# A change to a kernel

A Trainium2 kernel in raw Bass. Each change is traced through the code before it is run; then its result is given, and at the end why.

## The inputs

From the reference program:

~~~python
D_MODEL = 1024
BATCH = 1
SEQ = 256
DEPTH = 2
DEC_BATCH = 8
DEC_SEQ = 8
PAST_LEN = 2048
PAGE_SIZE = 128
N_META = 16
MIX_WIDTH = D_MODEL
POOL_WIDTH = MIX_WIDTH // 2
CONV_WIDTH = MIX_WIDTH - POOL_WIDTH
POOL_WINDOWS = (2, 4, 8, 16)
N_POOL_GROUPS = len(POOL_WINDOWS)
POOL_GROUP = POOL_WIDTH // N_POOL_GROUPS
POOL_BUF = max(POOL_WINDOWS) - 1
CONV_KERNEL = 31
CONV_BUF = CONV_KERNEL - 1
IN_COLS = POOL_WIDTH + 2 * CONV_WIDTH
D_FF = ((8 * D_MODEL // 3 + 255) // 256) * 256
N_EXPERTS = 8
TOP_K = 2
EXPERT_FF = 7 * D_MODEL // 2
N_DENSE = (DEPTH + 1) // 2
N_MOE = DEPTH // 2
RMS_EPS = 1e-6
LN_EPS = 1e-5
kernel_name = 'hybrid_pool_conformer_conv_decoder_step'
_drawn_inputs = setup_inputs
def setup_inputs(seed: int = 0) -> dict:
    key = jax.random.key(seed)
    ks = jax.random.split(key, 24)
    f32 = jnp.float32
    def nrm(k, shape, scale):
        return jax.random.normal(k, shape, f32) * scale
    return {
        'x_prompt': nrm(ks[0], (BATCH, SEQ, D_MODEL), 1.0),
        'x_sample': nrm(ks[1], (DEC_BATCH, DEC_SEQ, D_MODEL), 1.0),
        'state_pool': nrm(ks[2], (DEPTH, DEC_BATCH, POOL_BUF, POOL_WIDTH), 1.0),
        'state_conv': nrm(ks[3], (DEPTH, DEC_BATCH, CONV_BUF, CONV_WIDTH), 0.5),
        'meta_tokens': nrm(ks[4], (N_META, D_MODEL), 1.0),
        'norm1_g': 1.0 + nrm(ks[5], (DEPTH, D_MODEL), 0.02),
        'w_in': nrm(ks[6], (DEPTH, D_MODEL, IN_COLS), D_MODEL ** -0.5),
        'pool_w': nrm(ks[7], (DEPTH, N_POOL_GROUPS, POOL_GROUP, POOL_GROUP), POOL_GROUP ** -0.5),
        'pool_scale': 1.0 + nrm(ks[8], (DEPTH, POOL_WIDTH), 0.02),
        'conv_dw_w': nrm(ks[9], (DEPTH, CONV_KERNEL, CONV_WIDTH), CONV_KERNEL ** -0.5),
        'conv_dw_b': nrm(ks[10], (DEPTH, CONV_WIDTH), 0.02),
        'conv_ln_g': 1.0 + nrm(ks[11], (DEPTH, CONV_WIDTH), 0.02),
        'conv_ln_b': nrm(ks[12], (DEPTH, CONV_WIDTH), 0.02),
        'conv_pw_w': nrm(ks[13], (DEPTH, CONV_WIDTH, CONV_WIDTH), CONV_WIDTH ** -0.5),
        'w_out': nrm(ks[14], (DEPTH, MIX_WIDTH, D_MODEL), MIX_WIDTH ** -0.5),
        'norm2_g': 1.0 + nrm(ks[15], (DEPTH, D_MODEL), 0.02),
        'ffn_w_gate': nrm(ks[16], (N_DENSE, D_MODEL, D_FF), D_MODEL ** -0.5),
        'ffn_w_up': nrm(ks[17], (N_DENSE, D_MODEL, D_FF), D_MODEL ** -0.5),
        'ffn_w_down': nrm(ks[18], (N_DENSE, D_FF, D_MODEL), D_FF ** -0.5),
        'router_w': nrm(ks[19], (N_MOE, D_MODEL, N_EXPERTS), D_MODEL ** -0.5),
        'moe_w_gate': nrm(ks[20], (N_MOE, N_EXPERTS, D_MODEL, EXPERT_FF), D_MODEL ** -0.5),
        'moe_w_up': nrm(ks[21], (N_MOE, N_EXPERTS, D_MODEL, EXPERT_FF), D_MODEL ** -0.5),
        'moe_w_down': nrm(ks[22], (N_MOE, N_EXPERTS, EXPERT_FF, D_MODEL), EXPERT_FF ** -0.5),
        'final_norm_g': 1.0 + nrm(ks[23], (D_MODEL,), 0.02),
    }
def setup_inputs(seed=0):
    import zlib
    import numpy as np
    out = dict(_drawn_inputs(seed))
    spreads = {}
    factors = {}
    for name, (base, spread) in spreads.items():
        noise = np.random.default_rng([zlib.crc32(name.encode()), seed]).standard_normal(out[name].shape)
        drawn = base * np.exp(spread * noise) if base else spread * noise
        out[name] = jnp.asarray(drawn.astype(out[name].dtype))
    for name, factor in factors.items():
        out[name] = (out[name] * factor).astype(out[name].dtype)
    return out
~~~

## The kernel

This version passes the check below. Parts that the changes do not touch are left out, as marked.

~~~python
import math
from contextlib import ExitStack
import concourse.bass as bass
from concourse import mybir
F32 = mybir.dt.float32
F32R = mybir.dt.float32r
I32 = mybir.dt.int32
U32 = mybir.dt.uint32
ALU = mybir.AluOpType
ACT = mybir.ActivationFunctionType
AX = mybir.AxisListType
ds = bass.ds
P = 128
MM_BANKS = 6
RAW = 6
# ... lines 16 to 18 left out
def hybrid_trunk(nc, x_prompt, x_sample, state_pool, state_conv, meta_tokens, norm1_g, w_in, pool_w,
# ... lines 20 to 22 left out
    D = x_prompt.shape[2]
    SEQ, META = x_prompt.shape[1], meta_tokens.shape[0]
    DB, DS = x_sample.shape[0], x_sample.shape[1]
    L = w_in.shape[0]
    PW = state_pool.shape[3]
    CW = state_conv.shape[3]
    PB, CB = state_pool.shape[2], state_conv.shape[2]
    TAPS = conv_dw_w.shape[1]
# ... lines 31 to 33 left out
    KD = D // P
    TP = META + SEQ
    T = TP + DB * DS
    TT = T // 3
    KC = CW // P
    NG = PW // P
    NFT = FF // P
    WINDOWS = [2 << g for g in range(NG)]
    assert (L, KD, KC, NG, T % 3) == (2, 8, 4, 4, 0) and TT <= P
    PSEG, CSEG = PB + TP, CB + TP
# ... lines 44 to 49 stand in the diff
    Y_ORDER = (1, 0, 2, 3)
    DIAG_TAPS = SLOT // P
    VAR_AT = ((0, 1, 2), (1, 1, 5))
    WARM = (12, 10)
    PE_TAPS = (TAPS,) * len(PE_TILES)
    DIAG_PARTS = [[(0, DIAG_TAPS), (DIAG_TAPS, n)] for n in PE_TAPS]
    N_DIAG = 2 * len(PE_TILES)
    W_AT, D_AT = (0, 1, 2, 5, 6, 11), (3, 4, 7, 8, 9, 10)
    S_POOL_W, S_PW, S_OUT = 12, 13, 14
    ACT_DIAG = (0, 1, 5)
    MIX_SLOTS = 12 + N_DIAG
    DOWN_PARTS = [[6, 6, 5, 5], [6, 6, 5, 5], [8, 8, 6], [8, 8, 6]]
    FFN_BASE = MIX_SLOTS
    N_GU = 2 * (FF // 256)
    DOWN_BASE = FFN_BASE + N_GU
    MIX_BASE = [0, DOWN_BASE + sum(len(x) for x in DOWN_PARTS)]
    MOE_BASE = MIX_BASE[1] + MIX_SLOTS
# ... lines 67 to 80 left out
    GROUP = {}
# ... lines 82 to 109 left out
    with ExitStack() as ctx:
        def sem(name):
            return ctx.enter_context(nc.semaphore(name))
        def sb(name, shape, dt=F32, at=ctx):
            return at.enter_context(nc.sbuf_tensor(name, shape, dt))
# ... lines 115 to 119 left out
        ones = sb("ones", [P, P])
        before = sb("before", [P, P])
# ... lines 122 to 129 left out
        NG1, NG2, PSC, DWB, LNG, LNB = (0, KD), (16, KD), (32, NG), (40, KC), (48, KC), (56, KC)
        def col(l, which, k):
            c = which[0] + l * which[1] + k
            return params[:, c:c + 1]
        def tap(l, c, j):
            at = 64 + (l * KC + c) * TAPS + j
            return params[:, at:at + 1]
# ... lines 137 to 139 left out
        x_hi = sb("x_hi", [P, KD, T], F32R, dense)
        x_lo = sb("x_lo", [P, KD, T], F32R, dense)
# ... lines 142 to 147 left out
        y_pool = sb("y_pool", [P, NG, T], F32, mixer)
        m_hi = sb("m_hi", [P, KD, T], F32R, mixer)
        m_lo = sb("m_lo", [P, KD, T], F32R, mixer)
        pool_ext = sb("pool_ext", [P, NG, PEXT], F32, mixer)
        conv_ext = sb("conv_ext", [P, KC, CEXT], F32, mixer)
# ... lines 153 to 156 left out
        e_hi = m_hi[:, KC:, :].rearrange("p k t -> p (k t)")[:, 0:3 * CSEG].rearrange("p (c t) -> p c t", c=3)
        e_lo = m_lo[:, KC:, :].rearrange("p k t -> p (k t)")[:, 0:3 * CSEG].rearrange("p (c t) -> p c t", c=3)
# ... lines 159 to 163 left out
        first = ExitStack()
# ... lines 165 to 223 left out
        ps = ctx.enter_context(nc.psum_tensor("ps", [P, 8, 512], F32))
        SUM_BANK, TOKEN_SUMS = ps[:, 6, 0:T], ps[0:TT, 7, 0:3]
# ... lines 226 to 228 left out
        CONV_SUM = ps[:, 7, P:P + TP]
# ... lines 230 to 232 left out
        mm_done, evac = sem("mm_done"), sem("evac")
# ... lines 234 to 240 left out
        pooled, pooled_hi, pooled_lo = sem("pooled"), sem("pooled_hi"), sem("pooled_lo")
# ... lines 242 to 246 left out
        ln_centred, ln_sq = sem("ln_centred"), sem("ln_sq")
        ln_scaled, ln_act, ln_lo = sem("ln_scaled"), sem("ln_act"), sem("ln_lo")
# ... lines 249 to 290 left out
        def store_tiles(eng, half):
            cols = slice(D // 2 * half, D // 2 * (half + 1))
# ... lines 293 to 338 left out
        def pooled_at(g):
            k, hi, lo = (4 + g, x_hi, x_lo) if g in POOL_ORDER[2:] else (g - 2, m_hi, m_lo)
            return hi[:, k, :], lo[:, k, :]
# ... lines 342 to 391 left out
        def split_hi_dense(act, n):
            r, hi, lo = parts(n, slot_size(n))
            if is_diag(n):
# ... lines 395 to 402 left out
                for j in range(taps):
                    at = (l * KC + c) * TAPS + a + j
                    if k in ACT_DIAG:
                        nc.scalar.activation(hi[:, j * P:(j + 1) * P], ident[:], ACT.Copy,
                                             scale=tap_hi[:, at:at + 1].bitcast(F32)).then_inc(diag_hi_act, 1)
# ... lines 408 to 414 left out
        def split_lo_dense(dve, n):
            r, hi, lo = parts(n, slot_size(n))
# ... lines 417 to 437 left out
        def split_lo_pass(dve, p, i):
            r, hi, lo = parts(MOE_BASE + i)
# ... lines 440 to 443 left out
        def _(sp):
# ... lines 445 to 449 left out
            for n, (src, nk, ncol) in enumerate(SLOTS):
# ... lines 451 to 454 left out
                dst = raw[:, n % RAW, 0:nk * ncol].rearrange("p (k n) -> p k n", k=nk)
# ... lines 456 to 462 left out
                if FFN_BASE + RAW <= n <= FFN_BASE + RAW + CHUNKS:
                    c = n - FFN_BASE - RAW
                    for dst in ([xg_chunks[c]] if c < CHUNKS else []) + [obuf_chunks[c]]:
                        sp.dma_start(dst.rearrange("p (k n) -> p k n", k=KD),
                                     ones[:].unsqueeze(1).broadcast_to([P, KD, P])).then_inc(filled, 16)
            def load_expert(p, e):
                for j in range(NJ):
# ... lines 470 to 473 left out
                    for i, w, half, jj in todo:
# ... lines 475 to 477 left out
                        if w is moe_w_down:
                            src = we[:, (4 * jj + 2 * half) * P:(4 * jj + 2 * half + 2) * P, :]
                            src = src.rearrange("a (k p) n -> p (a k) n", p=P)
                            dst = raw_slot(n).rearrange("p (k n) -> p k n", k=2)
                        else:
                            src = we[:, 4 * half * P:4 * (half + 1) * P, 512 * jj:512 * (jj + 1)]
                            src = src.rearrange("a (k p) n -> p (a k) n", p=P)
                            dst = raw_slot(n).rearrange("p (k n) -> p k n", k=4)
                        sp.dma_start(dst, src).then_inc(landed[n % RAW], 16)
# ... lines 487 to 513 left out
        def _(pool):
            step = [0]
            def link(ins):
                step[0] += 1
                ins.then_inc(pool_step, 1)
                pool.wait_ge(pool_step, step[0])
# ... lines 520 to 544 left out
            def mixer_layer(l):
# ... lines 546 to 554 left out
                    squares(2 * l)
                else:
                    pool.wait_ge(evac, GROUP[("x", KD - 1)] + 1)
# ... lines 558 to 563 stand in the diff
                    src, shift = pool_ext[:, g, :], 1
                    for s in range(g + 1):
                        dst = win_sum[:, s % 2, :]
                        lo = 2 * shift - 1
                        link(nc.gpsimd.tensor_tensor(dst[:, lo:PEXT], src[:, lo:PEXT],
                                                     src[:, lo - shift:PEXT - shift], ALU.add))
                        src, shift = dst, 2 * shift
                    mean, win = win_sum[:, (g + 1) % 2, :], WINDOWS[g]
                    link(nc.gpsimd.tensor_scalar(mean[:, PB:PEXT], src[:, PB:PEXT], 1.0 / win, 0.0,
                                                 ALU.mult, ALU.add))
                    link(nc.gpsimd.tensor_tensor(mean[:, PB:PB + win - 1], src[:, PB:PB + win - 1],
# ... lines 575 to 590 left out
                else:
                    pool.wait_ge(mm_done, GROUP[("pool", 1, POOL_ORDER[-1])] + 1)
# ... lines 593 to 595 left out
                for i, (dst, rows) in enumerate(state_dsts(l)):
                    pool.wait_ge(evac, GROUP[("state", l, i)] + 1)
                    pool.dma_start(dst, state_io[0:rows, i, :]).then_inc(state_stored, 16)
# ... lines 599 to 658 left out
            pool.dma_start(last_bc, last_row.rearrange("(a t) -> a t", a=1).broadcast_to([P, T])).then_inc(last_landed, 16)
# ... lines 660 to 677 left out
        def split_hi_gu(act, i, s):
            r, hi, _ = parts(FFN_BASE + s)
            act.wait_ge(landed[(FFN_BASE + s) % RAW], i * 16 + loads(FFN_BASE + s))
            act.wait_ge(mm_done, i * 12 + (GU0 + 2 * (s - SPLIT + 1)))
            nc.scalar.activation(hi, r, ACT.Copy).then_inc(hi_done, 1)
        def split_lo_gu(dve, i, s):
            r, hi, lo = parts(FFN_BASE + s)
            dve.wait_ge(hi_done, i * 6 + (FFN_BASE + s + 1))
            nc.vector.tensor_tensor(lo, r, hi.bitcast(F32), ALU.subtract).then_inc(lo_done, 1)
        @block.scalar
        def _(act):
            split_to, split_at = splitter(act, split_hi_dense)
            step = [0]
            for (at, n), w in ((NG1, norm1_g), (NG2, norm2_g), (PSC, pool_scale), (DWB, conv_dw_b),
                               (LNG, conv_ln_g), (LNB, conv_ln_b)):
# ... lines 693 to 695 left out
            def x_hi_parts(i, l, which, ks=range(KD)):
                for k in ks:
                    if k == 0:
                        act.wait_ge(evac, max(h_group(i, 0), GROUP[("params",)] + 1))
                    act.wait_ge(evac, h_group(i, k))
# ... lines 701 to 707 stand in the diff
                        flat = dump[0:TT].rearrange("p k t -> p (k t)")[:, 0:D]
                        nc.scalar.activation(flat, x_tok[:, t, :], ACT.Square, accum_out=nt[0:TT, t, 3:4]
                                             ).then_inc(x_sq_done, 1)
                    act.dma_start(rw[:], router_w[0].rearrange("(k p) e -> p k e", p=P)).then_inc(rw_landed, 16)
                    act.wait_ge(taps_read, 1)
                    nc.scalar.activation(tap_hi[:], params[:, 64:], ACT.Copy).then_inc(tap_hi_done, 1)
                split_to(b + W_AT[2])
                split_to(b + D_AT[0])
                def past_rows():
                    act.wait_ge(evac, GROUP[("past_pool", l)])
                    act.wait_ge(mm_done, GROUP[("past_pool", l)] + 1)
                    nc.scalar.activation(
                        pool_ext[:, :, PSEG:PEXT].rearrange("p g (b t) -> p g b t", b=DB)[:, :, :, 0:PB],
                        ps[:, GROUP[("past_pool", l)] % MM_BANKS, 0:NG * DB * PB].rearrange(
                            "p (g b t) -> p g b t", g=NG, b=DB), ACT.Copy).then_inc(evac, 1)
                    for i in (0, 1):
                        act.wait_ge(mm_done, GROUP[("past_conv", l, i)] + 1)
                        nc.scalar.activation(
                            conv_ext[:, 2 * i:2 * i + 2, CSEG:CEXT].rearrange("p g (b t) -> p g b t", b=DB)[:, :, :, 0:CB],
                            ps[:, GROUP[("past_conv", l, i)] % MM_BANKS, 0:2 * DB * CB].rearrange(
                                "p (g b t) -> p g b t", g=2, b=DB), ACT.Copy).then_inc(evac, 1)
# ... lines 729 to 735 stand in the diff
                def gated(half):
                    for i in (0, 1):
                        c = 2 * half + i
                        act.wait_ge(z_scaled, KC * l + c + 1)
                        nc.scalar.activation(z[:, 2 + i, :], z[:, 2 + i, :], ACT.Tanh, scale=0.5
                                             ).then_inc(tanh_done, 1)
                    act.wait_ge(ext_zero, l + 1)
                    for q, c in enumerate(PE_TILES):
                        if c // 2 == half:
                            act.wait_ge(v_done, 8 * l + 2 * c + 1)
                            nc.scalar.activation(e_hi[:, q, :], conv_ext[:, c, 0:CSEG], ACT.Copy
# ... lines 747 to 750 left out
                conv_with_bias(PE_TILES[0])
                split_to(b + D_AT[2])
                gated(1)
# ... lines 754 to 763 stand in the diff
                pooled_high(POOL_ORDER[0])
                pooled_high(POOL_ORDER[1])
                split_to(b + S_POOL_W)
                conv_with_bias(PE_TILES[2])
                split_to(b + S_PW)
                for c in range(KC):
                    act.wait_ge(ln_centred, KC * l + c + 1)
                    nc.scalar.activation(z[:, c, :], y[:, c, :], ACT.Square).then_inc(ln_sq, 1)
# ... lines 772 to 783 stand in the diff
                pooled_high(POOL_ORDER[2])
                for m in range(KC):
                    if m == KC - 1:
                        pooled_high(POOL_ORDER[3])
                    m_high(("pw", l, m), NG + m, 1.0)
                for g in POOL_ORDER[2:]:
                    m_high(("pool", l, g), g, col(l, PSC, g))
# ... lines 791 to 796 left out
            nc.scalar.activation(w_hi[:, 0, 0:half], raw[:, 0, 0:half], ACT.Copy).then_inc(half_hi_done, 1)
            for k in range(KD // 2, KD):
                act.wait_ge(evac, GROUP[("x", k)])
                act.wait_ge(mm_done, GROUP[("x", k)] + 1)
                nc.scalar.activation(h[:, k, :], ps[:, GROUP[("x", k)] % MM_BANKS, 0:T], ACT.Copy).then_inc(evac, 1)
            x_hi_parts(0, 0, NG1, range(KD // 2))
            act.wait_ge(landed[0], 16)
            nc.scalar.activation(w_hi[:, 0, half:SLOT], raw[:, 0, half:SLOT], ACT.Copy).then_inc(hi_done, 1)
# ... lines 805 to 807 left out
            def gate_up(i, uu, split):
                u = i * 3 + uu
                split(2 * uu + 2)
                for x in (0, 1):
                    act.wait_ge(gate_scaled, u * 2 + (x + 1))
                    nc.scalar.activation(gs[:, x, :], gs[:, x, :], ACT.Silu).then_inc(silu_done, 1)
# ... lines 814 to 839 left out
            for t in range(3):
                act.wait_ge(mm_done, GROUP[("htok", t, 1)] + 1)
# ... lines 842 to 845 left out
            for t in range(3):
                act.wait_ge(hn_done, 3 + t + 1)
                nc.scalar.activation(hs[:, t, :], hn[:, t, :], ACT.Copy, scale=nt[0:TT, t, 1:2]).then_inc(hn_scaled, 1)
# ... lines 849 to 854 left out
            def out_copy(p):
                act.wait_ge(d_done, p + 1)
                act.wait_ge(o_stored, p * 16 + 16)
                for i in (0, 1):
                    nc.scalar.activation(o[:, 512 * i:512 * (i + 1)], D_[:, i, :], ACT.Copy).then_inc(o_done, 1)
            def expert_pass(p):
                def after(i):
                    for j in range(NJ):
                        c = p * NJ + j
                        if i == gate_slot(j) + 1:
                            act.wait_ge(g_done, c + 1)
                            act.wait_ge(e_f, c + 1)
                            nc.scalar.activation(act_s[:], G_, ACT.Silu).then_inc(e_silu, 1)
# ... lines 868 to 890 left out
            for i in (0, 1):
                if i:
                    act.wait_ge(d_done, n_pass + 1)
                nc.scalar.activation(o_hi[:, 512 * i:512 * (i + 1)], D_[:, i, :], ACT.Copy).then_inc(o_hi_done, 1)
# ... lines 895 to 898 left out
        def _(dve):
            split_to, split_at = splitter(dve, split_lo_dense)
            step = [0]
            def link(ins):
                step[0] += 1
                ins.then_inc(dve_step, 1)
                dve.wait_ge(dve_step, step[0])
            def bank(name):
                return ps[:, GROUP[name] % MM_BANKS, :]
            def made(name):
                dve.wait_ge(mm_done, GROUP[name] + 1)
# ... lines 910 to 943 left out
            for k in range(KD // 2):
                made(("x", k))
                nc.vector.tensor_copy(h[:, k, :], bank(("x", k))[:, 0:T]).then_inc(evac, 1)
            made(("params",))
            nc.vector.tensor_copy(params[:, 0:64], bank(("params",))[:, 0:64]).then_inc(evac, 1)
# ... lines 949 to 955 left out
            nc.vector.tensor_tensor(w_lo[:, 0, half:SLOT], raw[:, 0, half:SLOT], w_hi[:, 0, half:SLOT].bitcast(F32),
                                    ALU.subtract).then_inc(lo_done, 1)
# ... lines 958 to 960 left out
            def copy_states(l):
                for i, (_, rows) in enumerate(state_dsts(l)):
# ... lines 963 to 978 stand in the diff
                    prod_s = scratch[:].rearrange("p k t -> p (k t)")[:, T:T + HB * DS * TAPS].rearrange(
                        "p (b t j) -> p b t j", b=HB, t=DS)
                    for i in (0, 1):
                        past = samples(conv_ext[:, c, CSEG:CEXT])[:, HB * i:HB * (i + 1), :]
                        windows = bass.AP(past.tensor, past.offset, [*past.ap[0:2], [1, DS], [1, TAPS]])
                        link(nc.vector.tensor_tensor(prod_s, windows, taps, ALU.mult))
                        out = y[:, c, TP + HB * DS * i:TP + HB * DS * (i + 1)]
                        link(nc.vector.tensor_reduce(out.rearrange("p (b t) -> p b t", b=HB), prod_s, AX.X, ALU.add))
                    link(nc.vector.tensor_scalar(y[:, c, TP:T], y[:, c, TP:T], col(l, DWB, c), None, ALU.add))
# ... lines 988 to 1017 left out
                def gated(half):
# ... lines 1019 to 1027 left out
                    for q, c in enumerate(PE_TILES):
                        if c // 2 == half:
                            dve.wait_ge(e_hi_done, len(PE_TILES) * l + q + 1)
                            nc.vector.tensor_tensor(e_lo[:, q, :], conv_ext[:, c, 0:CSEG], e_hi[:, q, :].bitcast(F32),
                                                    ALU.subtract).then_inc(e_lo_done, 1)
# ... lines 1033 to 1054 left out
                dve.wait_ge(evac, GROUP[("conv", l, PE_TILES[0])] + 1)
# ... lines 1056 to 1062 left out
                conv_prompt(DVE_TILE, range(9, TAPS))
                dve.sem_inc(y_ready, 2)
                split_to(b + D_AT[5])
# ... lines 1066 to 1077 stand in the diff
                conv_samples(PE_TILES[2])
                dve.sem_inc(y_ready, 1)
                n = b + W_AT[5]
                r, hi, lo = parts(n)
                half = SLOT // 2
                def low_half(i, ready):
                    cols = slice(half * i, half * (i + 1))
                    nc.vector.tensor_tensor(lo[:, cols], r[:, cols], hi[:, cols].bitcast(F32), ALU.subtract).then_inc(ready, 1)
                split_to(n - 1)
                dve.wait_ge(hi_done, n + 1)
# ... lines 1088 to 1095 stand in the diff
                dve.sem_inc(sums_read, 1)
                split_to(b + S_PW)
                for g in POOL_ORDER[:2]:
                    pooled_low(g)
                rstd_by_token(("var", l), CW, 1e-5)
# ... lines 1101 to 1111 stand in the diff
                    m_low(("pool", l, g), g, col(l, PSC, g))
                split_to(b + S_OUT)
                pooled_low(POOL_ORDER[2])
                for m in range(KC):
                    if m == KC - 1:
                        pooled_low(POOL_ORDER[3])
                    m_low(("pw", l, m), NG + m)
                for g in POOL_ORDER[2:]:
                    m_low(("pool", l, g), g, col(l, PSC, g))
                split_to(b + S_OUT + 1)
                for s in range(4):
# ... lines 1123 to 1129 stand in the diff
                    if l == 1 and m == HALF_DONE[0]:
                        for t in range(3):
                            made(("htok", t, 0))
                            nc.vector.tensor_copy(yt[:, t, 0:512], bank(("htok", t, 0))[0:TT, :]).then_inc(evac, 1)
# ... lines 1134 to 1142 left out
                    if l == 0 and s == 1:
                        dve.wait_ge(rw_landed, 16)
                        for k in range(KD):
                            nc.vector.tensor_scalar(rwg[:, k, :], rw[:, k, :], col(1, NG2, k), None, ALU.mult).then_inc(rwg_done, 1)
# ... lines 1147 to 1151 left out
            def gate_up(i, uu, split):
                u = i * 3 + uu
                split(2 * uu + 2)
                for x in (0, 1):
                    dve.wait_ge(mm_done, u * 4 + (GU0 + x + 1))
# ... lines 1157 to 1160 left out
                for x in (0, 1):
                    dve.wait_ge(mm_done, u * 4 + (GU0 + x + 3))
# ... lines 1163 to 1179 left out
            for c, ks in enumerate(DOWN_PARTS):
# ... lines 1181 to 1185 left out
                for i in (0, 1):
# ... lines 1187 to 1189 left out
                    nc.vector.tensor_tensor(hh, hh, bank(name)[:, 0:T], ALU.add).then_inc(evac, 1)
# ... lines 1191 to 1311 left out
            def out_low(i):
                dve.wait_ge(o_hi_done, i + 1)
                cols = slice(512 * i, 512 * (i + 1))
# ... lines 1315 to 1324 left out
            for i in (0, 1):
                for t in range(3):
                    dve.wait_ge(last_done, 3 * i + t + 1)
                    cols = yt[:, t, 512 * i:512 * (i + 1)]
# ... lines 1329 to 1333 left out
            for t in range(3):
                for i in (0, 1):
                    cols = slice(512 * i, 512 * (i + 1))
# ... lines 1337 to 1339 left out
        def _(pe):
            def bank(name):
                return ps[:, GROUP[name] % MM_BANKS, :]
            def group(name):
                q = GROUP[name]
                if q >= MM_BANKS:
                    pe.wait_ge(evac, q - MM_BANKS + 1)
                return ps[:, q % MM_BANKS, :]
            def mm3(out, a_hi, a_lo, b_hi, b_lo, start, stop):
                nc.tensor.matmul(out, a_hi, b_hi, start=start, stop=False)
                nc.tensor.matmul(out, a_hi, b_lo, start=False, stop=False)
                return nc.tensor.matmul(out, a_lo, b_hi, start=False, stop=stop)
            def dense_slot(n, ncol):
                size = slot_size(n)
                _, hi, lo = parts(n, size)
                return (x.rearrange("p (k n) -> p k n", n=ncol) for x in (hi, lo))
            def sums(name, rhs, ready, count):
# ... lines 1357 to 1359 left out
                for c, x in enumerate(rhs):
                    pe.wait_ge(ready, count(c))
                    ins = nc.tensor.matmul(SUM_BANK, ones[:], x, start=(c == 0), stop=(c == len(rhs) - 1))
                ins.then_inc(sums_done, 1)
            def token_sums(name, x, ready, count):
                if SUMS[name]:
                    pe.wait_ge(sums_read, SUMS[name])
                pe.wait_ge(ready, count)
# ... lines 1368 to 1371 left out
            def spread(name, n):
                pe.wait_ge(sums_read, SUMS[name])
                pe.wait_ge(factors_done, n)
                nc.tensor.matmul(SUM_BANK, ones[0:TT, :], spread_in, start=True, stop=True).then_inc(sums_done, 1)
# ... lines 1376 to 1382 left out
            for k in range(KD):
                if k == KD // 2:
                    pe.wait_ge(par_landed, 16 * 6)
                    out = group(("params",))
                    nc.tensor.transpose(out[:, 0:64], par_rows[:], ident[0:64, 0:64]).then_inc(mm_done, 1)
                out = group(("x", k))
                for t in range(3):
# ... lines 1390 to 1396 stand in the diff
                for k in range(nk):
                    if k_ready:
                        k_ready(k)
# ... lines 1400 to 1406 stand in the diff
                pe.wait_ge(lo_done, n + 1)
            def turn_states(l):
                pe.wait_ge(packed, l + 1)
                srcs = [lambda g: z[:, g, 0:DB * PB],
# ... lines 1411 to 1413 left out
                        lambda g: conv_ext[:, g, CSEG - CB:CSEG]]
                for i, (_, rows) in enumerate(state_dsts(l)):
                    out = group(("state", l, i))
                    for g in range(NG):
# ... lines 1418 to 1424 stand in the diff
                    for i in halves:
                        ready = (lambda k: pe.wait_ge(x_lo_done, KD * 2 * l + k + 1)) if s == 0 and i == 0 else None
                        project(("win", l, 2 * WIN_ORDER[s] + i), n, i, 256, ready, between)
                if l == 0:
                    outs = [group(("win", 0, 2 * WIN_ORDER[0] + i)) for i in (0, 1)]
                    hi, lo = dense_slot(0, 256)
                    for q in (0, 1):
# ... lines 1432 to 1435 left out
                        for i in (0, 1):
                            cols = slice(P * i, P * (i + 1))
# ... lines 1438 to 1441 left out
                            if q:
                                ins.then_inc(mm_done, 1)
# ... lines 1444 to 1462 left out
                ins.then_inc(mm_done, 1)
                for i in (0, 1):
# ... lines 1465 to 1471 left out
                    ins.then_inc(mm_done, 1)
                w_in_slot(2)
                def mean_of(c):
# ... lines 1475 to 1481 stand in the diff
                for q, c in enumerate(PE_TILES):
                    if q == 1:
                        w_in_slot(3)
                        w_in_slot(4)
                    out = group(("conv", l, c))
                    pe.wait_ge(e_lo_done, len(PE_TILES) * l + q + 1)
                    for k, (first, end) in enumerate(DIAG_PARTS[q]):
                        n = b + D_AT[2 * q + k]
                        diag_taps += end - first
                        if 2 * q + k in ACT_DIAG:
                            hi_taps[0] += end - first
                            pe.wait_ge(diag_hi_act, hi_taps[0])
                        else:
                            hi_slots[0] += 1
                            pe.wait_ge(diag_hi_dve, hi_slots[0])
# ... lines 1497 to 1511 stand in the diff
                ins.then_inc(sums_done, 1)
                def square_sums():
                    pe.wait_ge(sums_read, SUMS[("var", l)])
                    for c in range(KC):
                        pe.wait_ge(ln_sq, KC * l + c + 1)
                        for t in range(3):
                            ins = nc.tensor.matmul(TOKEN_SUMS[:, t:t + 1], z[:, c, TT * t:TT * (t + 1)], ones[:, 0:1],
# ... lines 1519 to 1522 left out
                hi, lo = dense_slot(n, 256)
                for q in (0, 1):
# ... lines 1525 to 1528 left out
                    for i in (0, 1):
                        cols = slice(P * i, P * (i + 1))
                        for k in range(q * KD // 2, (q + 1) * KD // 2):
# ... lines 1532 to 1535 left out
                            ins = mm3(outs[i][:, 0:T], hi[:, k, cols], lo[:, k, cols], x_hi[:, k, :], x_lo[:, k, :],
                                      k == 0, k == KD - 1)
                        if q:
                            ins.then_inc(mm_done, 1)
                split_ready(b + S_POOL_W)
                for g in POOL_ORDER[:2]:
                    pool_map(g)
# ... lines 1543 to 1549 stand in the diff
                    pe.wait_ge(evac, GROUP[("wout", 1, k)] + 1)
                    if k == 0:
                        pe.wait_ge(rwg_done, KD)
                        pe.wait_ge(sums_read, SUMS[("spread var", 1)] + 1)
                    for t in range(3):
                        ins = nc.tensor.matmul(ps[0:TT, 6, NE * t:NE * (t + 1)], h[:, k, TT * t:TT * (t + 1)],
                                               rwg[:, k, :], start=(k == 0 and t == 0), stop=(k == KD - 1 and t == 2))
                    return ins
                for s in range(4):
                    split_ready(b + S_OUT + s)
                    hi, lo = dense_slot(b + S_OUT + s, 256)
                    for i in (0, 1):
                        out = group(("wout", l, 2 * s + i))
                        for k in M_ORDER:
# ... lines 1564 to 1570 stand in the diff
                    if l == 1 and s:
                        for k in (m - 3, m - 2):
                            logits(k)
# ... lines 1574 to 1578 left out
                    if l == 1 and m in HALF_DONE:
                        i = HALF_DONE.index(m)
                        for t in range(3):
# ... lines 1582 to 1585 left out
                            ins.then_inc(mm_done, 1)
# ... lines 1587 to 1591 left out
            def gate_up(i, uu):
                u = i * 3 + uu
                for s in (0, 1):
                    pe.wait_ge(lo_done, u * 2 + (FFN_BASE + s + 1))
                    hi, lo = dense_slot(FFN_BASE + 2 * uu + s, 256)
                    for x in (0, 1):
                        pe.wait_ge(evac, u * 4 + (GU0 + 2 * s + x - MM_BANKS + 1))
                        for k in range(KD):
                            cols = slice(P * x, P * (x + 1))
                            ins = mm3(gu_bank(uu, 2 * s + x), hi[:, k, cols], lo[:, k, cols], x_hi[:, k, :], x_lo[:, k, :],
                                      k == 0, k == KD - 1)
                        ins.then_inc(mm_done, 1)
# ... lines 1604 to 1609 left out
            for c, ks in enumerate(DOWN_PARTS):
                outs = [group(("down", 2 * c + i)) for i in (0, 1)]
                k0 = 0
                for part, nk in enumerate(ks):
                    split_ready(n)
                    hi, lo = dense_slot(n, 256)
                    pe.wait_ge(f_lo_done, min(k0 + nk, NFT))
                    for i in (0, 1):
                        for k in range(nk):
                            cols = slice(P * i, P * (i + 1))
                            ins = mm3(outs[i][:, 0:T], hi[:, k, cols], lo[:, k, cols], f_hi[:, k0 + k, :], f_lo[:, k0 + k, :],
                                      k0 + k == 0, k0 + k == NFT - 1)
                        if part == len(ks) - 1:
                            ins.then_inc(mm_done, 1)
# ... lines 1624 to 1649 left out
            def expert_pass(p):
# ... lines 1651 to 1656 left out
                def hidden(j, slot0, out, done):
                    for half in (0, 1):
# ... lines 1659 to 1662 left out
                        _, hi, lo = (x.rearrange("p (k n) -> p k n", k=4) for x in parts(MOE_BASE + i))
# ... lines 1664 to 1669 left out
                def down(j):
# ... lines 1671 to 1673 left out
                    for half in (0, 1):
                        i = down_slot(j) + half
                        pe.wait_ge(lo_done, p * ES + (MOE_BASE + i + 1))
                        _, hi, lo = (x.rearrange("p (k n) -> p k n", k=2) for x in parts(MOE_BASE + i))
                        last = j == NJ - 1 and half
                        for k, d in ([(k, d) for d in (0, 1) for k in (0, 1)] if last else
                                     [(k, d) for k in (0, 1) for d in (0, 1)]):
                            cols = slice(512 * d, 512 * (d + 1))
# ... lines 1682 to 1711 left out
            for i in (0, 1):
                pe.wait_ge(o_lo_done, i + 1)
                for t in range(3):
                    out = LAST_BANKS[3 * i + t][0:TT, :]
                    cols = slice(512 * i, 512 * (i + 1))
# ... lines 1717 to 1743 left out
~~~

## The check

Each version is built for the chip and then run in the instruction-level simulator with its race detector on. The run must end, and the outputs must be finite and agree with the reference within bounds. A version can fail by a data race, a semaphore race, a deadlock, NaN or inf, wrong values, a read of memory that it has not written, or a refusal by the build. The simulator fills memory that was never written with NaN and refuses most reads of bytes that still belong to an earlier tile.

## Change 1, to the kernel above

~~~diff
--- before.py
+++ after.py
@@ -44,6 +44,7 @@
     PS1, CS1 = PB + DS, CB + DS
     PEXT, CEXT = PSEG + DB * PS1, CSEG + DB * CS1
     HB = DB // 2
+    DEAD = (0, META)
     WIN_ORDER = [2, 4, 3, 5, 1, 0]
     POOL_ORDER = (2, 3, 0, 1)
     PE_TILES, DVE_TILE = (0, 2, 3), 1
@@ -558,6 +559,8 @@
                     pool.wait_ge(taps_read, 1)
                 link(nc.gpsimd.memset(pool_ext[:, :, 0:PB], 0.0))
                 link(nc.gpsimd.memset(conv_ext[:, :, 0:CB], 0.0))
+                if DEAD[l]:
+                    link(nc.gpsimd.memset(y[:, :, 0:DEAD[l]], 0.0))
                 pool.sem_inc(ext_zero, 1)
                 for g in POOL_ORDER:
                     pool.wait_ge(evac, GROUP[("win", l, g)] + 1)
@@ -701,7 +704,7 @@
                     nc.scalar.activation(x_hi[:, k, :], h[:, k, :], ACT.Copy, scale=col(l, which, k)
                                          ).then_inc(x_hi_done, 1)
             def mixer_layer(l):
-                b = MIX_BASE[l]
+                b, live = MIX_BASE[l], slice(DEAD[l], T)
                 if l == 0:
                     split_to(b + W_AT[1])
                     for t, dump in enumerate((y, z, scratch)):
@@ -729,7 +732,7 @@
                 def conv_with_bias(c):
                     act.wait_ge(evac, GROUP[("conv", l, c)])
                     act.wait_ge(mm_done, GROUP[("conv", l, c)] + 1)
-                    nc.scalar.activation(y[:, c, 0:TP], ps[:, GROUP[("conv", l, c)] % MM_BANKS, 0:TP], ACT.Identity,
+                    nc.scalar.activation(y[:, c, DEAD[l]:TP], ps[:, GROUP[("conv", l, c)] % MM_BANKS, DEAD[l]:TP], ACT.Identity,
                                          bias=col(l, DWB, c)).then_inc(y_prompt_ready, 1)
                     act.wait_ge(y_prompt_ready, len(PE_TILES) * l + PE_TILES.index(c) + 1)
                     act.sem_inc(evac, 1)
@@ -754,10 +757,10 @@
                 def pooled_high(g):
                     q = POOL_ORDER.index(g)
                     act.wait_ge(pooled, NG * l + q + 1)
-                    nc.scalar.activation(pooled_at(g)[0], y_pool[:, g, :], ACT.Copy).then_inc(pooled_hi, 1)
+                    nc.scalar.activation(pooled_at(g)[0][:, live], y_pool[:, g, live], ACT.Copy).then_inc(pooled_hi, 1)
                 def m_high(name, k, scale):
                     act.wait_ge(mm_done, GROUP[name] + 1)
-                    nc.scalar.activation(m_hi[:, k, :], ps[:, GROUP[name] % MM_BANKS, 0:T], ACT.Copy, scale=scale
+                    nc.scalar.activation(m_hi[:, k, live], ps[:, GROUP[name] % MM_BANKS, live], ACT.Copy, scale=scale
                                          ).then_inc(m_hi_done, 1)
                 split_to(b + D_AT[5])
                 conv_with_bias(PE_TILES[1])
@@ -772,12 +775,12 @@
                 for c in range(KC):
                     act.wait_ge(ln_scaled, KC * l + c + 1)
                     step[0] += 1
-                    nc.scalar.activation(z[:, c, :], y[:, c, :], ACT.Silu, scale=col(l, LNG, c), bias=col(l, LNB, c)
+                    nc.scalar.activation(z[:, c, live], y[:, c, live], ACT.Silu, scale=col(l, LNG, c), bias=col(l, LNB, c)
                                          ).then_inc(act_step, 1)
                     act.wait_ge(act_step, step[0])
                     if c == 0:
                         act.wait_ge(mm_done, GROUP[("win", l, 2 * WIN_ORDER[-1] + 1)] + 1)
-                    nc.scalar.activation(x_hi[:, c, :], z[:, c, :], ACT.Copy).then_inc(ln_act, 1)
+                    nc.scalar.activation(x_hi[:, c, live], z[:, c, live], ACT.Copy).then_inc(ln_act, 1)
                 for g in POOL_ORDER[:2]:
                     m_high(("pool", l, g), g, col(l, PSC, g))
                 split_to(b + S_OUT)
@@ -963,16 +966,16 @@
                     made(("state", l, i))
                     nc.vector.tensor_copy(state_io[0:rows, i, :], bank(("state", l, i))[0:rows, :]).then_inc(evac, 1)
             def mixer_layer(l):
-                b = MIX_BASE[l]
+                b, live = MIX_BASE[l], slice(DEAD[l], T)
                 def conv_prompt(c, taps):
-                    src, dst = conv_ext[:, c], y[:, c, 0:TP]
+                    src, dst, part = conv_ext[:, c], y[:, c, DEAD[l]:TP], CONV_SUM[:, DEAD[l]:TP]
                     for j in taps:
+                        window = src[:, DEAD[l] + j:j + TP]
                         if j == 0:
-                            link(nc.vector.tensor_scalar(CONV_SUM, src[:, j:j + TP], tap(l, c, j), col(l, DWB, c),
-                                                         ALU.mult, ALU.add))
+                            link(nc.vector.tensor_scalar(part, window, tap(l, c, j), col(l, DWB, c), ALU.mult, ALU.add))
                         else:
-                            link(nc.vector.scalar_tensor_tensor(CONV_SUM if j < TAPS - 1 else dst, src[:, j:j + TP],
-                                                                tap(l, c, j), CONV_SUM, ALU.mult, ALU.add))
+                            link(nc.vector.scalar_tensor_tensor(part if j < TAPS - 1 else dst, window, tap(l, c, j), part,
+                                                                ALU.mult, ALU.add))
                 def conv_samples(c):
                     at = 64 + (l * KC + c) * TAPS
                     taps = params[:, at:at + TAPS].unsqueeze(1).unsqueeze(1).broadcast_to([P, HB, DS, TAPS])
@@ -1066,12 +1069,13 @@
                 def pooled_low(g):
                     hi, lo = pooled_at(g)
                     dve.wait_ge(pooled_hi, NG * l + POOL_ORDER.index(g) + 1)
-                    nc.vector.tensor_tensor(lo, y_pool[:, g, :], hi.bitcast(F32), ALU.subtract).then_inc(pooled_lo, 1)
+                    nc.vector.tensor_tensor(lo[:, live], y_pool[:, g, live], hi[:, live].bitcast(F32), ALU.subtract
+                                            ).then_inc(pooled_lo, 1)
                 def m_low(name, k, scale=None):
                     dve.wait_ge(m_hi_done, KD * l + M_ORDER.index(k) + 1)
-                    src, hi = bank(name)[:, 0:T], m_hi[:, k, :].bitcast(F32)
-                    ins = (nc.vector.tensor_tensor(m_lo[:, k, :], src, hi, ALU.subtract) if scale is None else
-                           nc.vector.scalar_tensor_tensor(m_lo[:, k, :], src, scale, hi, ALU.mult, ALU.subtract))
+                    src, hi = bank(name)[:, live], m_hi[:, k, live].bitcast(F32)
+                    ins = (nc.vector.tensor_tensor(m_lo[:, k, live], src, hi, ALU.subtract) if scale is None else
+                           nc.vector.scalar_tensor_tensor(m_lo[:, k, live], src, scale, hi, ALU.mult, ALU.subtract))
                     ins.then_inc(evac, 1)
                 conv_samples(PE_TILES[1])
                 dve.sem_inc(y_ready, 1)
@@ -1088,8 +1092,8 @@
                 low_half(0, pool_half_lo)
                 dve.wait_ge(sums_done, SUMS[("mean", l)] + 1)
                 for c in range(KC):
-                    nc.vector.scalar_tensor_tensor(y[:, c, :], SUM_BANK, -1.0 / CW, y[:, c, :], ALU.mult, ALU.add
-                                                   ).then_inc(ln_centred, 1)
+                    nc.vector.scalar_tensor_tensor(y[:, c, live], SUM_BANK[:, live], -1.0 / CW, y[:, c, live],
+                                                   ALU.mult, ALU.add).then_inc(ln_centred, 1)
                 low_half(1, lo_done)
                 split_at[0] = n + 1
                 dve.wait_ge(ln_centred, KC * (l + 1))
@@ -1101,11 +1105,11 @@
                 pool_in(5, 0)
                 dve.wait_ge(sums_done, SUMS[("spread var", l)] + 1)
                 for c in range(KC):
-                    nc.vector.tensor_tensor(y[:, c, :], y[:, c, :], SUM_BANK, ALU.mult).then_inc(ln_scaled, 1)
+                    nc.vector.tensor_tensor(y[:, c, live], y[:, c, live], SUM_BANK[:, live], ALU.mult).then_inc(ln_scaled, 1)
                 pool_in(5, 1)
                 for c in range(KC):
                     dve.wait_ge(ln_act, KC * l + c + 1)
-                    nc.vector.tensor_tensor(x_lo[:, c, :], z[:, c, :], x_hi[:, c, :].bitcast(F32), ALU.subtract
+                    nc.vector.tensor_tensor(x_lo[:, c, live], z[:, c, live], x_hi[:, c, live].bitcast(F32), ALU.subtract
                                             ).then_inc(ln_lo, 1)
                 dve.sem_inc(sums_read, 1)
                 for g in POOL_ORDER[:2]:
@@ -1123,7 +1127,7 @@
                     for i in (0, 1):
                         m = 2 * s + i
                         made(("wout", l, m))
-                        nc.vector.tensor_tensor(h[:, m, :], h[:, m, :], bank(("wout", l, m))[:, 0:T], ALU.add
+                        nc.vector.tensor_tensor(h[:, m, live], h[:, m, live], bank(("wout", l, m))[:, live], ALU.add
                                                 ).then_inc(evac, 1)
                     if l == 1 and m == STATE_AFTER:
                         copy_states(1)
@@ -1390,7 +1394,7 @@
                     ins = nc.tensor.transpose(out[:, TT * t:TT * (t + 1)], x_tok[:, t, P * k:P * (k + 1)], ident[0:TT, 0:TT])
                 ins.then_inc(mm_done, 1)
             keep_busy(WARM[1])
-            def project(name_of, n, i, ncol, k_ready, between=None):
+            def project(name_of, n, i, ncol, k_ready, between=None, live=slice(0, T)):
                 out = group(name_of)
                 hi, lo = dense_slot(n, ncol)
                 nk = slot_size(n) // ncol
@@ -1400,7 +1404,7 @@
                     if between:
                         between(k)
                     cols = slice(P * i, P * (i + 1))
-                    ins = mm3(out[:, 0:T], hi[:, k, cols], lo[:, k, cols], x_hi[:, k, :], x_lo[:, k, :],
+                    ins = mm3(out[:, live], hi[:, k, cols], lo[:, k, cols], x_hi[:, k, live], x_lo[:, k, live],
                               k == 0, k == nk - 1)
                 ins.then_inc(mm_done, 1)
             def split_ready(n):
@@ -1418,7 +1422,7 @@
                         ins = nc.tensor.transpose(out[0:rows, P * g:P * (g + 1)], srcs[i](g), ident[:])
                     ins.then_inc(mm_done, 1)
             def mixer_layer(l):
-                b = MIX_BASE[l]
+                b, live = MIX_BASE[l], slice(DEAD[l], T)
                 def w_in_slot(s, halves=(0, 1), between=None):
                     n = b + W_AT[s]
                     split_ready(n)
@@ -1475,7 +1479,8 @@
                     pe.wait_ge(y_ready, KC * l + Y_ORDER.index(c) + 1)
                     if c in PE_TILES:
                         pe.wait_ge(y_prompt_ready, len(PE_TILES) * l + PE_TILES.index(c) + 1)
-                    return nc.tensor.matmul(SUM_BANK, ones[:], y[:, c, :], start=(c == Y_ORDER[0]), stop=(c == Y_ORDER[-1]))
+                    return nc.tensor.matmul(SUM_BANK[:, live], ones[:], y[:, c, live], start=(c == Y_ORDER[0]),
+                                            stop=(c == Y_ORDER[-1]))
                 hi_taps = [sum(z - a for k, (a, z) in enumerate(sum(DIAG_PARTS, [])) if k in ACT_DIAG) * l]
                 hi_slots = [(N_DIAG - len(ACT_DIAG)) * l]
                 diag_taps = sum(PE_TAPS) * l
@@ -1497,15 +1502,16 @@
                         pe.wait_ge(diag_lo_done, diag_taps)
                         hi, lo = dense_slot(n, P)
                         for j in range(first, end):
-                            ins = mm3(out[:, 0:TP], hi[:, j - first, :], lo[:, j - first, :], e_hi[:, q, j:j + TP],
-                                      e_lo[:, q, j:j + TP], j == 0, j == PE_TAPS[q] - 1)
+                            cols = slice(DEAD[l] + j, j + TP)
+                            ins = mm3(out[:, DEAD[l]:TP], hi[:, j - first, :], lo[:, j - first, :], e_hi[:, q, cols],
+                                      e_lo[:, q, cols], j == 0, j == PE_TAPS[q] - 1)
                         ins.then_inc(mm_done if k else w_used, 1)
                 def pool_map(g):
                     out = group(("pool", l, g))
                     hi, lo = dense_slot(b + S_POOL_W, P)
                     pe.wait_ge(pooled_lo, NG * l + POOL_ORDER.index(g) + 1)
                     x = pooled_at(g)
-                    mm3(out[:, 0:T], hi[:, g, :], lo[:, g, :], x[0], x[1], True, True).then_inc(mm_done, 1)
+                    mm3(out[:, live], hi[:, g, :], lo[:, g, :], x[0][:, live], x[1][:, live], True, True).then_inc(mm_done, 1)
                 pe.wait_ge(sums_read, SUMS[("mean", l)])
                 for c in Y_ORDER:
                     ins = mean_of(c)
@@ -1543,7 +1549,7 @@
                 split_ready(b + S_PW)
                 for m in range(KC):
                     ready = (lambda k: pe.wait_ge(ln_lo, KC * l + k + 1)) if m == 0 else None
-                    project(("pw", l, m), b + S_PW, m, CW, ready)
+                    project(("pw", l, m), b + S_PW, m, CW, ready, live=live)
                 for g in POOL_ORDER[2:]:
                     pool_map(g)
                 def logits(k):
@@ -1564,7 +1570,7 @@
                             if s == 0 and i == 0:
                                 pe.wait_ge(evac, GROUP[("pool", l, k) if k < NG else ("pw", l, k - NG)] + 1)
                             cols = slice(P * i, P * (i + 1))
-                            ins = mm3(out[:, 0:T], hi[:, k, cols], lo[:, k, cols], m_hi[:, k, :], m_lo[:, k, :],
+                            ins = mm3(out[:, live], hi[:, k, cols], lo[:, k, cols], m_hi[:, k, live], m_lo[:, k, live],
                                       k == M_ORDER[0], k == M_ORDER[-1])
                         ins.then_inc(mm_done, 1)
                     m = 2 * s + 1
~~~

### Trace

1. The hunks in order.
- `DEAD = (0, META)` adds (0, 16).
- Pool zeroes `y[:, :, 0:16]` in layer 1, before `ext_zero`.
- ACT defines `live = slice(DEAD[l], T)`. It narrows the `conv_with_bias`, `pooled_high`, `m_high` and Silu accesses and the `x_hi` writes.
- DVE narrows `conv_prompt` (CONV_SUM, bank 7), `pooled_low`, `m_low`, centring, scaling, `x_lo` and the addition into `h`.
- PE gives `project` a `live` argument. It narrows the mean sum (bank 6), the conv groups, `pool_map`, the `pw` calls and the `wout` groups.
- No existing wait or increment is removed. Only `pool_step` gains one step.

2. The sizes. TP = 16 + 256 = 272 and T = 272 + 64 = 336, so TT = 112. Layer 0 has `live` = 0:336, and every slice equals the old one. Layer 1 has 16:336, 320 columns, and its prompt part is 16:272, 256 columns. Every matmul output stays within 512 fp32 of one bank.

3. Do the shifted windows pair the right elements? In `conv_prompt` the old output t at tap j reads `src[t + j]`. The new window is `src[:, DEAD[l] + j:j + TP]`. For j = 0 it is 16:272, for j = 15 it is 31:287, and for j = 30 it is 46:302. CSEG = 30 + 272 = 302, so the last one ends at the segment. All have 256 elements, and `part` is `CONV_SUM[:, 16:272]`, also 256. The destination at j = 30 is `y[:, c, 16:272]`. Output 16 reads `src[16 + j]`, as before. Tap 0 writes all of `part` before tap 1 reads it, and `link` waits on `dve_step` between them.

4. The PE convolution uses `cols = slice(DEAD[l] + j, j + TP)`, the same arithmetic, into `out[:, 16:272]`. The start flag is at j = 0 and covers the same 256 columns that every later tap accumulates, so no column adds onto an old partial sum. `e_hi` is still written over 0:CSEG, including the meta positions that output 16 needs. `conv_with_bias` reads exactly 16:272 of that bank. The `win` projections that go through `project` call it without `live`, so they keep the default 0:336, and the direct `mm3` loop of the last `win` slot writes `0:T`; `pool_ext` and `conv_ext` stay complete.

5. Who reads columns 0:16 of `y` in layer 1? The first full-width reader is ACT: `nc.scalar.activation(z[:, c, :], y[:, c, :], ACT.Square)`. The conv writers no longer touch these columns, and centring leaves them alone. Their contents come from the new memset, hence squares of 0. PE's `square_sums` then reads `z[:, c, TT * t:TT * (t + 1)]`: tile t = 0 covers 0:112 with sixteen zeros, t = 1 covers 112:224, and t = 2 covers 224:336. The token variance of a dead token is 0, and `rstd_by_token(("var", l), CW, 1e-5)` is passed 1e-5, so the inverse root is finite, about 316. This matters because `spread` multiplies by all 112 rows of `spread_in`: one NaN there could spoil other columns. The zeros prevent that.

6. Is the memset ordered before that read? Pool runs `link(memset y)`, whose `pool.wait_ge(pool_step, step[0])` waits for completion, and then `pool.sem_inc(ext_zero, 1)`. ACT in `gated` waits `ext_zero >= l + 1`, which is 2 in layer 1, before `e_hi`. `gated(1)` stands earlier in ACT's stream than the Square loop. The value 2 can come only after the second increment. That chain is sound even though issue order alone would not be.

7. Could the memset hit an earlier user of those bytes? Layer 0 reads `y` in ACT's Silu and DVE's scaling. Later layer 0 results, `wout` and the FFN additions into `h`, depend on them. Layer 1's Pool branch calls `squares(2 * l)`, whose body and destination are left out, as are the allocation of `y` and any overlay. The neighbouring memsets of `pool_ext` and `conv_ext` show that mixer memory is reused at this point. They do not prove the bytes of `y` free. `prod_s` starts at `scratch` offset T, which suggests but does not prove that the temporary sum lives in `scratch` 0:T. This stays a residual risk. Against DVE and ACT conv writes in layer 1 the memset is disjoint: 0:16 against 16:336.

8. Mean and centring: PE writes `SUM_BANK[:, 16:336]` from `y[:, c, 16:336]`, started at c = 1 and stopped at c = 3. ACT fills 16:272 for tiles 0, 2 and 3, DVE fills 16:272 for tile 1, and `conv_samples` fills 272:336. `y_ready` and `y_prompt_ready` are still awaited. DVE centres only `live`. `spread` later starts a fresh full-width write in bank 6, and DVE reads its 16:336.

9. The tail of the mixer. ACT writes `z` and `x_hi` over 16:336, DVE writes `x_lo` over the same, and `pw` reads `x_hi[:, k, live]` and `x_lo[:, k, live]`. `pool_map` writes and reads `live` of what `pooled_high` and `pooled_low` wrote. `m_hi` and `m_lo` are written and read over 16:336, so stale `e_hi` bytes sharing the upper `m_hi` are not consumed at 0:16. Each `wout` group starts at `M_ORDER[0]` and DVE adds 16:336. All group counts keep one increment each.

10. What does layer 1 leave in `h[:, m, 0:16]`? It holds the finite layer 0 result. `logits` and `htok` read all 336 columns, so the meta tokens are routed with different values. Token rows are separate in a matmul, so other rows keep their values. The routing may put different counts on experts. Capacity and pass-count code is left out, so a static bound over all tokens cannot be confirmed. Wrong values would appear if meta rows are output; `store_tiles` is mostly hidden. Since layer 1 is the last layer and its mixer inputs remain full, nothing printed later mixes tokens.

11. Operand legality. The memset is Pool on SBUF, with no PSUM access. Offset 16 in fp32 is 64 bytes, aligned. DVE's centring and scaling take one tensor from PSUM and one from SBUF, and `conv_prompt` has `part` as its only PSUM tensor input. Each closure's `live` is defined in its own `mixer_layer`, and `project` has its own argument. A 320-column or 256-column operand raises no rule in the Trainium skill.

12. Weighing. The riskiest new access is Pool's write of `y[:, :, 0:16]`. Toward its reader it is closed by `pool.sem_inc(ext_zero, 1)` and ACT's `act.wait_ge(ext_zero, l + 1)`; toward earlier users only hidden lines could contradict it. The other doubts are hidden meta rows in the output and expert capacity. The printed lines show a consistent restriction with the one full-width reader served, so a pass is expected.

Verdict before the run: it passes the check (chance of passing: 86 in 100).

### Result

The version passed the check. It also gave the right result on a Trainium2 chip.

## Why change 1 passed

A near version read memory that it had not written, or went out of bounds:

~~~text
RuntimeError: Attempt to read data for sbuf tensor y (id: 33) accessed memory that's potentially conflicting with
  - f_lo (line 115, 
~~~

From that version to this one:

~~~diff
--- before.py
+++ after.py
@@ -560,4 +560,6 @@
                 link(nc.gpsimd.memset(pool_ext[:, :, 0:PB], 0.0))
                 link(nc.gpsimd.memset(conv_ext[:, :, 0:CB], 0.0))
+                if DEAD[l]:
+                    link(nc.gpsimd.memset(y[:, :, 0:DEAD[l]], 0.0))
                 pool.sem_inc(ext_zero, 1)
                 for g in POOL_ORDER:
~~~

The weak place is columns 0:16 of `y` in layer 1. After the change `conv_with_bias` and `conv_prompt` start at `DEAD[l]` = 16, and centring covers only `live`. Yet ACT's `nc.scalar.activation(z[:, c, :], y[:, c, :], ACT.Square)` still reads all 336 columns, and PE's `square_sums` takes 0:112 of `z` for t = 0.

`nc.gpsimd.memset(y[:, :, 0:DEAD[l]], 0.0)` gives that read owned, finite bytes. The chain is `link`'s wait on `pool_step`, then `pool.sem_inc(ext_zero, 1)`, then `act.wait_ge(ext_zero, l + 1)` in `gated`, which stands ahead of the Square loop on ACT.

The near version differs only by the missing memset. The simulator stopped it reading `y`, because those bytes potentially conflict with `f_lo`, another tensor over the same SBUF bytes. The message names no reading instruction; likely it is the Square.

The rule is the checker's, stated by the task and the message: most reads of bytes still belonging to an earlier tensor are refused. The zeros also give dead tokens variance 0, so with the printed 1e-5 the inverse root stays finite before `spread` sums over the 112 token rows. What leftover `f_lo` values would do to the outputs is not run.

The trace in hindsight. The forecast was right. Steps 5 and 6 decided it: the full-width Square reader, and the `pool_step` and `ext_zero` chain that orders the memset before it. Recounted, 16:336 is 320 columns, 46:302 is 256, and 1e-5 gives about 316. One aside in step 7 is false: it takes the temporary sum to live in `scratch` 0:T, but the printed `CONV_SUM = ps[:, 7, P:P + TP]` puts the convolution's sum in PSUM bank 7, as step 1 says. The verdict did not rest on it. Step 7 left open which memory `y` overlays; the near message names `f_lo`, and the pass shows no conflict in the simulator, though the wait before the memset is left out. Step 10 rested on left-out lines: the body of `htok`, the expert capacity and `store_tiles` are not printed, and "nothing printed later mixes tokens" covers only what is printed. The pass and the right result on the chip settle those doubts for this check's inputs only.

To carry over. When a change narrows the writes of a reused SBUF tensor to live columns, list each reader that keeps the full width, and check that the skipped columns were last written through that same tensor, with finite values, by a write ordered before that reader.
